# Two-layer retention and RWKV hybrid with gated feed-forward, prefill and decode

A Trainium2 kernel in Tile, and a series of changes to it. Each change is traced through the code, then its result is given.

The kernel runs `DEPTH` = 2 layers over 256 prefill positions and 8 decode positions, with eight retention heads, eight RWKV head pairs and a gated feed-forward part in each layer. `Stream` loads the weights by DMA and splits them into a high and a low part on the scalar and vector engines, and `proj` and `contract` accumulate three products per 128-block in an `st` bank of PSUM. Most other work is written as generators that `tick` resumes between those matmuls; they take one of five `pw` banks with `pget` and return it with `pput`. Python counters (`take`, `acq`, `rel`) and chains of one kind of task keep the issue order within the slots, while Tile adds the semaphores and gives a slot on only after the last access to its earlier tile. A root-mean-square norm is formed from `self.acc` and `self.sq` in `g_rstd`, which leaves the reciprocal root in `self.R`.

## The inputs

The reference program's inputs, by name, type and shape:

~~~text
x_prompt: float32 [1, 256, 2048]
x_sample: float32 [8, 1, 2048]
state_ret: float32 [2, 8, 8, 128, 128]
state_rwkv: float32 [2, 8, 16, 64, 64]
state_shift: float32 [2, 8, 2048]
w_in: float32 [2, 2048, 7456]
w_in_vres: float32 [1, 2048, 32]
mu_shift: float32 [2, 3360]
mu_shift_vres: float32 [1, 32]
ret_ln_w: float32 [2, 1024]
rwkv_w0: float32 [2, 1024]
rwkv_w_up: float32 [2, 64, 1024]
rwkv_a0: float32 [2, 1024]
rwkv_a_up: float32 [2, 64, 1024]
rwkv_g_up: float32 [2, 160, 1024]
rwkv_v0: float32 [1, 1024]
rwkv_v_up: float32 [1, 32, 1024]
rwkv_k_k: float32 [2, 1024]
rwkv_k_a: float32 [2, 1024]
rwkv_r_k: float32 [2, 16, 64]
rwkv_ln_w: float32 [2, 1024]
rwkv_ln_b: float32 [2, 1024]
w_out: float32 [2, 2048, 2048]
g_attn: float32 [2, 2048]
g_ffn: float32 [2, 2048]
w_gate: float32 [2, 2048, 5632]
w_up: float32 [2, 2048, 5632]
w_down: float32 [2, 5632, 2048]
g_final: float32 [2048]
~~~

## The kernel

This version passes the check below. Parts that the changes do not touch are left out, as marked.

~~~python
import math
from contextlib import ExitStack
import numpy as np
import concourse.bacc as bacc
import concourse.bass as bass
import concourse.tile as tile
from concourse import mybir
from concourse.bass_utils import run_bass_kernel_spmd
F32 = mybir.dt.float32
F32R = mybir.dt.float32r
AF = mybir.ActivationFunctionType
ALU = mybir.AluOpType
AX = mybir.AxisListType
PSUM = bass.MemoryType.PSUM
DRAM = bass.MemoryType.DRAM
P = 128
D = 2048
KB = D // P
SEQ = 256
NS = 8
T = SEQ + NS
TP = T + NS
DEPTH = 2
HR = 8
NP = 8
CW = 64
NC = SEQ // CW
WID = 1024
D_FF = 5632
FB = D_FF // P
FQ = 4
FBQ = FB // FQ
RET_COLS = 4096
R_DECAY, R_AAA, R_GATE, R_MV = 64, 64, 160, 32
PAST = 2048
RC = 8
RAW_BUFS = 4
CH = 4
HI_BUFS, LO_BUFS = 5, 4
AHEAD = 3
CAP = {"st": 3, "pw": 5, "qa": 2, "qb": 2, "qc": 2, "gy": 2, "blk": 27, "TM": 8, "y": 1, "mx": 1}
TA, RR, LV, UB, US, U2, DB = 4, 2, 2, 4, 5, 4, 5
NORM_EPS = 1e-6
RET_EPS = 1e-5
RWKV_EPS = 64e-5
KAPPA = 0.5 * math.exp(-0.5)
GAMMA = [1.0 - 2.0 ** (-5 - h) for h in range(HR)]
ORDER = [("p", 0), ("p", 1), ("p", 2), ("r", 0), ("p", 3), ("r", 1), ("p", 4), ("r", 2), ("p", 5), ("p", 6), ("r", 3), ("p", 7), ("r", 4), ("r", 5), ("r", 6), ("r", 7)]
W_OUT = ([0, 1, 2, 3], [8, 9, 10, 11, 4], [12, 13, 14, 15, 5, 6, 7])
SB = 16
VC = {}
# ... lines 52 to 57 left out
NV = _n
def bc(ap, axis, n):
    u = ap.unsqueeze(axis)
    s = list(u.shape)
    s[axis] = n
    return u.to_broadcast(s)
def aps(vals):
    for x in vals:
        if hasattr(x, "tensor") and hasattr(x, "free_size"):
            yield x
class Clock:
    LAT = 60
    def __init__(self):
        self.te = dict.fromkeys(("tensor", "vector", "scalar", "gpsimd", "sync"), 0.0)
        self.dma = 0.0
        self.w, self.r, self.rings = {}, {}, {}
        self.task = None
    @property
    def now(self):
        return self.te["tensor"]
    def tile(self, key, bufs, ap):
        ring = self.rings.setdefault(key, [])
        n = ap.tensor.name
        if len(ring) == bufs:
            old = ring.pop(0)
            self.r[n] = max(self.r.get(old, 0.0), self.w.get(old, 0.0))
        ring.append(n)
    def at(self, *vals):
        return max(self.w.get(x.tensor.name, 0.0) for x in vals)
    def cost(self, eng, op, out, size, ins):
        if eng == "tensor":
            if op == "transpose":
                return 110, 175
            return (0.4617 * size, 165) if out_is_r(ins) else (1.72 * max(size, 64), 175)
        if eng == "vector":
            return (size + 150) / 0.96, 0
        if eng == "scalar":
            return 210 + 0.833 * size, 0
        return (1220 if size <= 4 and op == "tensor_tensor" else 280 + 2.2 * size), 0
    def add(self, eng, op, a, kw):
        vals = list(a) + list(kw.values())
        out = kw["out"] if "out" in kw else a[0]
# ... lines 100 to 124 left out
def out_is_r(ins):
    return ins[0].dtype == F32R
class Watch:
    def __init__(self, eng, name, clock):
        self.eng, self.name, self.clock = eng, name, clock
    def __getattr__(self, op):
        f = getattr(self.eng, op)
        def g(*a, **kw):
            self.clock.add(self.name, op, a, kw)
            return f(*a, **kw)
        setattr(self, op, g)
        return g
class Core:
    def __init__(self, nc, clock):
        for n in clock.te:
            setattr(self, n, Watch(getattr(nc, n), n, clock))
class Pool:
    def __init__(self, pool, name, bufs, clock):
        self.pool, self.name, self.bufs, self.clock = pool, name, bufs, clock
    def tile(self, shape, dtype, name, tag=None, bufs=None):
        kw = {"tag": tag} if tag else {}
        if bufs:
            kw["bufs"] = bufs
        t = self.pool.tile(shape, dtype, name=name, **kw)
        self.clock.tile((self.name, tag or name), bufs or self.bufs, t)
        return t
class Stream:
    def __init__(self, nc, pools, src, ahead):
        self.nc, self.pools, self.src = nc, pools, src
        self.n = src.shape[0] * RC // CH
        self.raw, self.hi, self.lo = {}, {}, {}
        self.loaded = self.his = self.los = self.pos = 0
        self.ahead = ahead
    def load(self):
        w = self.pools[0].tile([P, RC, P], F32, name="w_raw")
        self.nc.sync.dma_start(out=w, in_=self.src[self.loaded])
        self.raw[self.loaded] = w
        self.loaded += 1
    def part(self, c):
        r, i = divmod(c, RC // CH)
        return self.raw[r][:, i * CH:(i + 1) * CH]
    def make_hi(self, c):
        while self.his <= min(c, self.n - 1):
            r = self.his // (RC // CH)
            while self.loaded < min(self.src.shape[0], r + RAW_BUFS - 1):
                self.load()
            h = self.hi[self.his] = self.pools[1].tile([P, CH, P], F32R, name="w_hi")
            self.nc.scalar.activation(out=h, in_=self.part(self.his), func=AF.Copy)
            self.his += 1
    def make_lo(self, c):
        while self.los <= min(c, self.n - 1):
            l = self.lo[self.los] = self.pools[2].tile([P, CH, P], F32R, name="w_lo")
            self.nc.vector.tensor_tensor(out=l, in0=self.part(self.los), in1=self.hi[self.los].bitcast(F32),
                                         op=ALU.subtract)
            self.los += 1
    def next(self):
        c, i = divmod(self.pos, CH)
        on = self.ahead > 0
        self.make_hi(c + self.ahead + (on and i > 0))
        self.make_lo(c + self.ahead - (on and i < 2))
        self.pos += 1
        return self.hi[c][:, i], self.lo[c][:, i]
EARLY = 150
GATE = 200
RANK = {"seq": 1, "levels": 2, "solve": 2, "pair": 3, "out": 3, "ret": 4, "rout": 4, "dec": 1, "state": 3, "upd": 6}
class Task:
    def __init__(self, gen, pos, kind):
        self.gen, self.pos, self.at, self.done = gen, pos, 0.0, False
        self.fin = self.step = 0.0
        self.held = []
        self.rank = RANK.get(kind, 0)
        self.slow = kind in ("state", "upd")
class Kern:
    def __init__(self, ctx, tc, a, o):
# ... lines 199 to 201 left out
        def pool(name, bufs=1, **kw):
            return Pool(ctx.enter_context(tc.tile_pool(name=name, bufs=bufs, **kw)), name, bufs, self.clock)
        self.const = pool("const")
        self.blk = pool("blk", bufs=CAP["blk"])
        self.st = pool("st", bufs=CAP["st"], space=PSUM)
        self.pw = pool("pw", space=PSUM)
        self.banks = list(range(CAP["pw"]))
        self.slots, self.slot_of = {t: list(range(CAP[t])) for t in ("qa", "qb", "qc", "gy")}, {}
        self.rp = pool("rp", bufs=2)
        self.sm = pool("sm", bufs=4)
        self.un = pool("un", bufs=3)
        self.de = pool("de", bufs=4)
        self.dr = pool("dr", bufs=2, space=DRAM)
        self.stream = Stream(nc, (pool("w_raw", RAW_BUFS), pool("w_hi", HI_BUFS), pool("w_lo", LO_BUFS)), a["ws"],
                             AHEAD)
        self.pre = []
        self.tasks, self.pos, self.used, self.last = [], 0, dict.fromkeys(CAP, 0), {}
        self.vf = self.dr.tile([NP, P, T], F32, name="vfirst", bufs=1)
    def spawn(self, gen, delay=1, kind=None, rank=None):
        t = Task(self.chain(kind, self.last.get(kind), gen) if kind else gen, self.pos + delay, kind or rank)
        if kind:
            self.last[kind] = t
        self.tasks.append(t)
        return t
    def chain(self, kind, prev, gen):
        while prev is not None and not prev.done:
            yield 1
        yield from gen
    def tick(self, idle=False):
        self.pos += 1
        ck = self.clock
# ... lines 233 to 249 left out
        if idle and not ran:
            later = [t.at for t in self.tasks if t.at > ck.now]
            ck.te["tensor"] = min(later) if later else ck.now + 100
    def need(self, *tasks):
        while not all(t.done for t in tasks):
            self.tick(True)
    def take(self, tag, n=1):
        while self.used[tag] + n > CAP[tag]:
            self.tick(True)
        self.used[tag] += n
    def wait(self, *tasks):
        while not all(t is None or t.done for t in tasks):
            yield 1
        at = max([0.0] + [t.fin for t in tasks if t is not None])
        if at > self.clock.now:
            yield (at,)
    def ready(self, tasks, i):
        while len(tasks) <= i or not tasks[i].done:
            yield 1
        if tasks[i].fin > self.clock.now:
            yield (tasks[i].fin,)
    def acq(self, tag, n=1):
        while self.used[tag] + n > CAP[tag]:
            yield 1
        self.used[tag] += n
    def rel(self, *tags):
        for t in tags:
            self.used[t] -= 1
    def own(self, tag, name):
        i = self.slots[tag].pop(0)
        t = self.rp.tile([P, T], F32, name=name, tag=f"{tag}{i}", bufs=1)
        self.slot_of[t.tensor.name] = i
        return t
    def give(self, tag, t):
        self.slots[tag].append(self.slot_of.pop(t.tensor.name))
        self.rel(tag)
    def pget(self):
        yield from self.acq("pw")
        i = self.banks.pop(0)
        self.clock.task.held.append(i)
        return self.pw.tile([P, 512], F32, name="pw", tag=f"pw{i}", bufs=1)
    def pput(self):
        self.rel("pw")
        self.banks.append(self.clock.task.held.pop())
    def early(self):
        nc, c = self.nc, self.const
        self.nkap = c.tile([P, 1], F32, name="c_nkap")
        nc.vector.memset(self.nkap, -KAPPA)
        self.warm = c.tile([P, 1], F32, name="c_warm")
        nc.scalar.activation(out=self.warm, in_=self.nkap, func=AF.Tanh)
        self.vec = c.tile([P, NV], F32, name="c_vec")
        self.hv = c.tile([P, 48], F32, name="c_hv")
        self.omu = c.tile([P, 27], F32, name="c_omu")
        self.hs = c.tile([P, KB, 9], F32, name="c_hs")
        self.hp = [None] * (KB // 2)
        self.x = [None] * KB
        self.hd = self.dr.tile([KB // 2, P, 2, T], F32, name="h_spill", bufs=1)
        self.ropeR = c.tile([P, 2, T], F32, name="c_ropeR")
        self.R = c.tile([P, TP], F32, name="c_R")
    def consts(self):
        nc, a, c = self.nc, self.a, self.const
        def load(name, shape):
            t = c.tile(shape, F32, name="c_" + name)
            nc.sync.dma_start(out=t, in_=a[name])
            return t
# ... lines 315 to 321 left out
        self.ones = c.tile([P, P], F32, name="c_ones")
        nc.vector.memset(self.ones, 1.0)
        self.nhalf = c.tile([P, 4], F32, name="c_nhalf")
        nc.vector.memset(self.nhalf, -0.5)
        nc.vector.memset(self.R[:, T:TP], 1.0)
        self.rms = c.tile([P, 3], F32, name="c_rms")
        nc.vector.memset(self.rms, 1.0)
        self.bd = []
        for nm in ("b", "k", "v"):
            t = c.tile([P, NC, P], F32, name="bd" + nm)
            nc.gpsimd.memset(t, 0.0)
            self.bd.append(t)
        self.rT = c.tile([P, 2, P], F32, name="c_rT")
        nc.gpsimd.memset(self.rT, 0.0)
        self.XA = [c.tile([P, T], F32, name=f"c_xa{i}") for i in range(3)]
        for t in self.XA:
            nc.gpsimd.memset(t, 0.0)
        self.mp = [c.tile([P, TP + 1], F32, name=f"mix_p{i}") for i in range(CAP["mx"])]
        for t in self.mp:
            nc.gpsimd.memset(t[:, 0:1], 0.0)
    def v(self, name, i, n=1):
        j = VC[name] + i
        return self.vec[:, j:j + n]
    def layer_consts(self, l):
# ... lines 346 to 352 left out
        ts(out=self.omu, in0=self.vec[:, 0:27], scalar1=-1.0, scalar2=1.0, op0=ALU.mult, op1=ALU.add)
        ts(out=hv[:, 0:24], in0=v("w0", 0, 24), scalar1=0.5, scalar2=None, op0=ALU.mult)
        ts(out=hv[:, 24:32], in0=v("k_k", 0, 8), scalar1=0.5, scalar2=None, op0=ALU.mult)
        ts(out=hv[:, 32:40], in0=v("k_a", 0, 8), scalar1=0.5, scalar2=None, op0=ALU.mult)
        ts(out=hv[:, 40:48], in0=hv[:, 32:40], scalar1=-1.0, scalar2=1.0, op0=ALU.mult, op1=ALU.add)
        ts(out=v("rlnw", 0, 8), in0=v("rlnw", 0, 8), scalar1=0.5, scalar2=None, op0=ALU.mult)
    def new_h(self, j):
        self.take("TM")
        self.hp[j] = self.rp.tile([P, 2, T], F32, name="h", tag="TM", bufs=8)
    def h(self, k):
        return self.hp[k // 2][:, k % 2]
    def block(self):
        yield from self.acq("blk")
        return self.blk.tile([P, 2, TP], F32R, name="blk")
    def proj(self, n, last=False):
        nc = self.nc
        self.take("st")
        ps = self.st.tile([P, 512], F32, name="st")[:, 0:n]
        for k in range(KB):
            if self.xt[k] is not None:
                self.need(self.xt[k])
                self.xt[k] = None
            hi, lo = self.stream.next()
            if self.pre:
                self.first_x()
            nc.tensor.matmul(ps, lhsT=hi, rhs=self.x[k][:, 0, 0:n], start=k == 0, stop=False)
            nc.tensor.matmul(ps, lhsT=hi, rhs=self.x[k][:, 1, 0:n], start=False, stop=False)
            nc.tensor.matmul(ps, lhsT=lo, rhs=self.x[k][:, 0, 0:n], start=False, stop=k == KB - 1)
            if last:
                self.rel("blk")
            self.tick()
        return ps
    def contract(self, ds, tasks, last=False):
        nc = self.nc
        self.take("st")
        ps = self.st.tile([P, 512], F32, name="st")[:, 0:T]
        n = len(ds)
        for k, d in enumerate(ds):
# ... lines 391 to 397 left out
            nc.tensor.matmul(ps, lhsT=hi, rhs=t[:, 0, 0:T], start=k == 0, stop=False)
            nc.tensor.matmul(ps, lhsT=hi, rhs=t[:, 1, 0:T], start=False, stop=False)
            nc.tensor.matmul(ps, lhsT=lo, rhs=t[:, 0, 0:T], start=False, stop=k == n - 1)
            if last:
                self.rel("blk")
            self.tick()
        return ps
    def g_mix(self, ps, mu, d, key, tag, rows=P, bufs=2):
        nc = self.nc
        yield from self.wait(self.t_rstd)
        yield from self.acq("mx")
        pt = self.mp.pop(0)
        nc.vector.tensor_tensor(out=pt[:, 1:TP + 1], in0=ps, in1=self.R, op=ALU.mult)
        self.rel("st")
        yield 3
        t = self.rp.tile([P, T], F32, name="mix_d", tag="md", bufs=1)
        nc.scalar.activation(out=t[:, 0:SEQ], in_=pt[:, 0:SEQ], func=AF.Copy, scale=self.vec[:, mu:mu + 1])
        nc.vector.tensor_scalar(out=t[:, SEQ:T], in0=pt[:, T + 1:TP + 1], scalar1=self.vec[:, mu:mu + 1], scalar2=None,
                                op0=ALU.mult)
        yield 3
        if tag in CAP:
            yield from self.acq(tag)
            out = self.own(tag, "mix_" + key)
        else:
            out = self.rp.tile([P, T], F32, name="mix_" + key, tag=tag, bufs=bufs)
        nc.vector.scalar_tensor_tensor(out=out[:rows], in0=pt[:rows, 1:T + 1], scalar=self.omu[:rows, mu:mu + 1],
                                       in1=t[:rows], op0=ALU.mult, op1=ALU.add)
        self.mp.append(pt)
        self.rel("mx")
        d[key] = out
    def g_lora(self, l, j, ps):
# ... lines 429 to 443 left out
        t2 = self.rp.tile([P, T], F32, name="lora_t2", tag="ta", bufs=TA)
# ... lines 445 to 447 left out
    def tr(self, out, in_, k=P):
        self.nc.tensor.transpose(out, in_, self.ident[:k, :k])
    def mms(self, out, pairs):
        for i, (lhsT, rhs) in enumerate(pairs):
            self.nc.tensor.matmul(out, lhsT=lhsT, rhs=rhs, start=i == 0, stop=i == len(pairs) - 1)
    def g_four(self, fn):
        ps = yield from self.pget()
        for c in range(NC):
            fn(ps[:, c * P:(c + 1) * P], c)
        yield 2
        return ps.rearrange("p (c q) -> p c q", c=NC)
    def g_pair(self, l, p, mix, lora, free, d, Y):
        nc, rp, un = self.nc, self.rp, self.un
        xwa, sg1, sgv = self.XA
        up = rp.tile([P, 3, P], F32, name="up", tag="up", bufs=1)
        nc.sync.dma_start(out=up, in_=self.a["up"][l, p, :, 0:3])
        vf = None
        if l > 0:
            vf = rp.tile([P, T], F32, name="vfl", tag="vf", bufs=1)
            nc.sync.dma_start(out=vf, in_=self.vf[p])
        yield 13
        yield from self.wait(*lora)
        psw = yield from self.pget()
        self.mms(psw[:, 0:T], [(up[:, 0], xwa)])
        yield 2
        tw = rp.tile([P, T], F32, name="tw", tag="tw", bufs=1)
# ... lines 474 to 478 left out
        ta = rp.tile([P, T], F32, name="ta", tag="ta", bufs=TA)
        nc.scalar.activation(out=ta, in_=psa[:, 0:T], func=AF.Tanh, scale=0.5, bias=self.a0h[:, p:p + 1])
        self.pput()
        cum = rp.tile([P, NC, CW + 1], F32, name="cum", tag="cum", bufs=1)
# ... lines 483 to 487 left out
        if l > 0:
# ... lines 489 to 491 left out
            tv = rp.tile([P, T], F32, name="tv", tag="ta", bufs=TA)
            nc.scalar.activation(out=tv, in_=ps[:, 0:T], func=AF.Tanh, scale=0.5, bias=self.v0h[:, p:p + 1])
            self.pput()
        km = rp.tile([P, T], F32, name="km", tag="km", bufs=1)
# ... lines 496 to 498 left out
        cf = rp.tile([P, NC, CW + 1], F32, name="cf", tag="cf")
        nc.scalar.activation(out=cf, in_=cum, func=AF.Exp, scale=-KAPPA)
        ic = rp.tile([P, NC, CW], F32, name="ic", tag="ic", bufs=1)
        nc.scalar.activation(out=ic, in_=cum[:, :, 1:CW + 1], func=AF.Exp, scale=KAPPA)
        def c4(ap):
            return ap[:, 0:SEQ].rearrange("p (c t) -> p c t", c=NC)
        def mm(lhsT, rhs):
            return lambda out, c: nc.tensor.matmul(out, lhsT=lhsT[:, c], rhs=rhs[:, c], start=True, stop=True)
        yield from self.ready(mix, 0)
        k = d["k"]
        sq = rp.tile([P, SEQ], F32, name="sqk", tag="ta", bufs=TA)
        nc.scalar.activation(out=sq, in_=k[:, 0:SEQ], func=AF.Square, scale=self.v("k_k", p))
        q1 = rp.tile([P, T], F32, name="q1", tag="ta", bufs=TA)
        nc.vector.scalar_tensor_tensor(out=q1, in0=ta, scalar=1.0, in1=k, op0=ALU.add, op1=ALU.mult)
        nc.gpsimd.tensor_tensor(out=km, in0=km, in1=k, op=ALU.mult)
        AR = rp.tile([P, NC, 2, CW], F32, name="AR", tag="AR")
# ... lines 515 to 528 left out
        dn = self.sm.tile([P, NC], F32, name="dn")
# ... lines 530 to 534 left out
        di = self.sm.tile([P, NC], F32, name="di")
# ... lines 536 to 539 left out
        rk = rp.tile([P, T], F32, name="rk", tag="ta", bufs=TA)
# ... lines 541 to 545 left out
        LA = rp.tile([P, NC, P], F32, name="LA", tag="LA")
# ... lines 547 to 553 left out
        KA = rp.tile([P, NC, P], F32, name="KA", tag="KA")
# ... lines 555 to 557 left out
        TM = [rp.tile([P, NC, P], F32, name=f"TM{i}", tag="TM", bufs=CAP["TM"]) for i in range(3)]
# ... lines 559 to 593 left out
        bv = rp.tile([P, T], F32, name="bv", tag="bv")
# ... lines 595 to 599 left out
        d["chain"] = self.spawn(self.g_chain(l, p, t_solve, sv, AR, cf, LA, KA, TM, bv, Y), 1)
    def g_chain(self, l, p, t_solve, sv, AR, cf, LA, KA, TM, bv, Y):
        t = self.spawn(self.g_levels(t_solve, sv, LA), 1, "levels")
        yield from self.wait(t)
        t = self.spawn(self.g_seq(l, p, sv, AR, cf, LA, KA, TM, bv, Y), 1, "seq")
        yield from self.wait(t)
    def masked(self, LA, i, tag, bufs):
        m = self.rp.tile([P, NC, P], F32, name="Lm", tag=tag, bufs=bufs)
        self.nc.gpsimd.tensor_tensor(
            out=m.rearrange("p c (a b) -> p c a b", a=2), in0=bc(LA[:, :, 0:CW], 2, 2),
            in1=bc(self.m_lv[:, i].rearrange("p (a b) -> p a b", a=2), 1, NC), op=ALU.mult)
        return m
    def g_levels(self, t_solve, sv, LA):
        nc, rp = self.nc, self.rp
        yield from self.wait(t_solve)
        Xc = sv["X"]
        X = rp.tile([P, NC, P], F32, name="X", tag="lv", bufs=LV)
        XT = rp.tile([P, NC, P], F32, name="XT", tag="XT", bufs=2)
        def mm(lhsT, rhs):
            return lambda out, c: nc.tensor.matmul(out, lhsT=lhsT[:, c], rhs=rhs[:, c], start=True, stop=True)
        m = self.masked(LA, 0, "lv", LV)
        for q, t in enumerate((X, XT)):
            eng = nc.gpsimd if q else nc.vector
            eng.tensor_tensor(out=t.rearrange("p c (b k) -> p c b k", k=SB), in0=bc(Xc[:, q], 2, P // SB),
                              in1=bc(self.m_b8, 1, NC), op=ALU.mult)
        yield 8
        for lev in range(2):
            ps = yield from self.g_four(mm(m, X))
            Pm = rp.tile([P, NC, P], F32, name="Pm", tag="lv", bufs=LV)
            nc.scalar.activation(out=Pm, in_=ps, func=AF.Copy)
            self.pput()
            if lev == 0:
                m = self.masked(LA, 1, "m1", 1)
            yield 5
            ps = yield from self.g_four(mm(Pm, XT))
            nc.vector.tensor_tensor(out=XT, in0=XT, in1=ps, op=ALU.subtract)
            self.pput()
            if lev == 0:
                X = rp.tile([P, NC, P], F32, name="X", tag="lv", bufs=LV)
                nc.vector.transpose(X.rearrange("p c q -> p (c q)"), XT.rearrange("p c q -> p (c q)"))
                yield 7
        sv["XT"] = XT
    def g_seq(self, l, p, sv, AR, cf, LA, KA, TM, bv, Y):
        nc, rp, un = self.nc, self.rp, self.un
        XT = sv["XT"]
        o = rp.tile([P, 2, P], F32, name="o", tag="o", bufs=2)
        S = None
        lo, hi = slice(0, 64), slice(64, 128)
        for c in range(NC):
            ar = AR[:, c].rearrange("p a b -> p (a b)")
            bT, kT, vT = (TM[i][:, c] for i in range(3))
            py = yield from self.pget()
            nc.tensor.matmul(py[:, 0:P], lhsT=KA[:, c], rhs=vT, start=True, stop=c == 0)
            if c > 0:
                nc.tensor.matmul(py[:, 0:P], lhsT=ar, rhs=S, start=False, stop=True)
            yield 1
            rT = self.rT[:, c % 2]
            nc.scalar.activation(out=rT[lo, lo], in_=py[lo, lo], func=AF.Copy, scale=-1.0)
            nc.scalar.activation(out=rT[hi, hi], in_=py[lo, hi], func=AF.Copy, scale=-1.0)
            oc = un.tile([P, P], F32, name="oc", tag="us", bufs=US)
            nc.scalar.activation(out=oc[hi], in_=py[hi, 0:P], func=AF.Copy)
            self.pput()
            ct = cf[:, c, CW:CW + 1]
            if c > 0:
                sc = un.tile([P, P], F32, name="Sc", tag="us", bufs=US)
                nc.scalar.activation(out=sc, in_=S, func=AF.Copy, scale=ct)
            pS = yield from self.pget()
            nc.tensor.matmul(pS[:, 0:P], lhsT=kT, rhs=vT, start=True, stop=False)
            yield (self.clock.at(rT),)
            pz = yield from self.pget()
            nc.tensor.matmul(pz[:, 0:P], lhsT=XT[:, c], rhs=rT, start=True, stop=True)
            yield 1
            Z = un.tile([P, P], F32, name="Z", tag="Z", bufs=2)
            nc.scalar.activation(out=Z, in_=pz[:, 0:P], func=AF.Copy)
            self.pput()
            yield 3
            nc.tensor.matmul(pS[:, 0:P], lhsT=bT, rhs=Z, start=False, stop=True)
            yield 1
            Sn = un.tile([P, P], F32, name="S", tag="S", bufs=2)
            if c == 0:
                nc.scalar.activation(out=Sn, in_=pS[:, 0:P], func=AF.Copy, scale=ct)
            else:
                nc.vector.scalar_tensor_tensor(out=Sn, in0=pS[:, 0:P], scalar=ct, in1=sc, op0=ALU.mult, op1=ALU.add)
            self.pput()
            S = Sn
            po = yield from self.pget()
            nc.tensor.matmul(po[:, 0:P], lhsT=LA[:, c], rhs=Z, start=True, stop=True)
            yield 1
            nc.vector.tensor_tensor(out=o[64 * (c % 2):64 * (c % 2) + 64, c // 2], in0=po[hi, 0:P], in1=oc[hi],
                                    op=ALU.add)
            self.pput()
            yield 2
        for hh in range(2):
            s = slice(64 * hh, 64 * hh + 64)
            nc.sync.dma_start(out=self.o["srp"][l, 2 * p + hh], in_=S[s, s])
        self.rel("TM", "TM", "TM")
        self.spawn(self.g_out(l, p, o, bv, Y), 1, "out")
    def g_out(self, l, p, o, bv, Y):
# ... lines 698 to 700 left out
        upg = rp.tile([P, 2, P], F32, name="upg", tag="upg", bufs=1)
# ... lines 702 to 710 left out
        y = rp.tile([P, SEQ], F32, name="y", tag="y", bufs=1)
# ... lines 712 to 733 left out
    def g_solve(self, LA, sv):
# ... lines 735 to 737 left out
        scr = self.dr.tile([NC, 2, CW, CW], F32, name="scr_l")
        nc.sync.dma_start(out=scr.rearrange("c h j i -> (h j) c i"), in_=LA[:, :, 0:CW])
        X = sm.tile([n, 2, SB, SB], F32, name="sv_x", bufs=1)
        nc.sync.dma_start(out=X[:, 0], in_=self.a["id16"])
        yield 6
        M = sm.tile([n, SB, SB], F32, name="sv_m", bufs=1)
# ... lines 744 to 748 left out
        for j in range(SB - 1):
            m = SB - 1 - j
            t = sm.tile([n, SB * SB // 4], F32, name="sv_t", bufs=2)
# ... lines 752 to 759 left out
        scx = self.dr.tile([2, n, SB, SB], F32, name="scr_x")
        nc.sync.dma_start(out=scx.rearrange("q n i c -> n q (i c)"), in_=X.rearrange("n q i c -> n q (i c)"))
        yield 6
        Xc = sm.tile([P, 2, NC, SB], F32, name="sv_c", bufs=2)
# ... lines 764 to 767 left out
    def g_norm(self, x, eps, rows=P, tag=None):
        nc, sm = self.nc, self.sm
        G, d = x.shape[1], x.shape[2]
        st = sm.tile([P, G, 6], F32, name="bst")
        mv = sm.tile([P, G, 2], F32, name="bmv")
# ... lines 773 to 777 left out
        ve = sm.tile([P, G], F32, name="bve")
        nc.vector.tensor_scalar(out=ve[:rows], in0=mv[:rows, :, 1], scalar1=eps, scalar2=None, op0=ALU.add)
        yield 8
        rs = sm.tile([P, G], F32, name="brs")
        nc.gpsimd.tensor_tensor(out=rs[:rows], in0=ve[:rows], in1=self.nhalf[:rows, 0:G], op=ALU.pow)
        yield 4
        on = self.un.tile([P, G, d], F32, name="on", tag=tag or "u", bufs=3 if tag == "onr" else 2 if tag else UB)
# ... lines 785 to 789 left out
    def g_rwkv_decode(self, l, pds):
# ... lines 791 to 793 left out
        scr = self.dr.tile([NS, NP, 2, 6, CW], F32, name="scr_dec")
        rows = 6 * NS
        for g in range(2):
            dt = de.tile([P, 4, P], F32, name="dec_t", tag="d", bufs=DB)
# ... lines 798 to 808 left out
        dv = de.tile([P, 6, CW], F32, name="dec_v", bufs=1)
# ... lines 810 to 812 left out
        t = sm.tile([P, CW], F32, name="dec_sq")
        nc.vector.tensor_tensor(out=t, in0=kr, in1=kr, op=ALU.mult)
        n2 = sm.tile([P, 1], F32, name="dec_n2", bufs=1)
        nc.vector.tensor_reduce(out=n2, in_=t, axis=AX.X, op=ALU.add)
        nc.vector.tensor_scalar(out=n2, in0=n2, scalar1=1e-24, scalar2=None, op0=ALU.max)
        ni = sm.tile([P, 1], F32, name="dec_ni")
        nc.vector.reciprocal(out=ni, in_=n2)
        kn = sm.tile([P, CW], F32, name="dec_kn", bufs=1)
        nc.vector.tensor_scalar(out=kn, in0=ka, scalar1=ni, scalar2=-1.0, op0=ALU.mult, op1=ALU.mult)
        wr = sm.tile([P, CW], F32, name="dec_wr", bufs=1)
        nc.vector.tensor_tensor(out=wr, in0=w, in1=r, op=ALU.mult)
        od = de.tile([P, CW], F32, name="dec_o", bufs=1)
        sa = sm.tile([P, CW], F32, name="dec_sa", bufs=1)
        VB = 8
        S = self.dec_load(l, 0)
        for j in range(CW // VB):
            js = slice(j * VB, j * VB + VB)
            yield (self.clock.at(S),)
            tm = de.tile([P, VB, CW], F32, name="dT", tag="d", bufs=DB)
# ... lines 832 to 838 left out
            S = nxt
        dd = sm.tile([P, 2], F32, name="dec_dd")
        for i, x in enumerate((kn, km)):
            t = sm.tile([P, CW], F32, name="dec_sq")
# ... lines 843 to 849 left out
        o2 = self.un.tile([P, 2, CW], F32, name="o2", tag="u", bufs=UB)
# ... lines 851 to 856 left out
        yd = sm.tile([P, NP, NS], F32, name="dec_y", bufs=1)
# ... lines 858 to 873 left out
    def dec_load(self, l, j):
        S = self.de.tile([P, 8, CW], F32, name="dS", tag="d", bufs=DB)
        self.nc.sync.dma_start(out=S, in_=self.a["s_rwkv"][l, :, 8 * j:8 * j + 8])
        return S
    def g_update(self, l):
        nc, de = self.nc, self.de
        w, v, km, sa, kn = self.upd
        VB = 8
        for j in range(CW // VB):
            js = slice(j * VB, j * VB + VB)
            S = de.tile([P, VB, CW], F32, name="uS", tag="d", bufs=DB)
# ... lines 885 to 888 left out
            for x, y in ((v, km), (sa, kn)):
                t = de.tile([P, VB, CW], F32, name="uT", tag="d", bufs=DB)
# ... lines 891 to 895 left out
    def put(self, Y, y):
        nc = self.nc
        nc.gpsimd.tensor_copy(out=Y[:, 0, SEQ:T], in_=y)
        nc.gpsimd.tensor_tensor(out=Y[:, 1, SEQ:T], in0=y, in1=Y[:, 0, SEQ:T].bitcast(F32), op=ALU.subtract)
    def g_rope(self, ps, d, key, tag):
        nc, rp = self.nc, self.rp
        yield from self.wait(self.t_rstd)
        sw = rp.tile([P, T], F32, name="rsw", tag="rr", bufs=RR)
        nc.scalar.activation(out=sw[0:64], in_=ps[64:128], func=AF.Copy)
# ... lines 905 to 914 left out
    def g_v(self, ps, d):
        yield from self.acq("qc")
        v = self.own("qc", "rv")
        self.nc.vector.tensor_tensor(out=v, in0=ps, in1=self.R[:, 0:T], op=ALU.mult)
        d["v"] = v
        d["v8"] = self.sm.tile([P, NS], F32, name="v8", bufs=6)
        self.nc.vector.tensor_tensor(out=d["v8"], in0=ps[:, SEQ:T], in1=self.R[:, SEQ:T], op=ALU.mult)
        self.rel("st")
        yield 1
    def g_gate(self, ps, d):
# ... lines 925 to 930 left out
        th = self.rp.tile([P, T], F32, name="rth", tag="rr", bufs=RR)
# ... lines 932 to 935 left out
    def g_ret_qk(self, l, h, d):
        nc = self.nc
        q, k = d["q"], d["k"]
        scr = self.dr.tile([NS, 2, P], F32, name="scr_qk", bufs=3)
# ... lines 940 to 944 left out
        qt = self.sm.tile([NS, 2 * P], F32, name="qkt", bufs=1)
# ... lines 946 to 951 left out
    def g_ret_state(self, l, h, d, scr):
# ... lines 953 to 955 left out
        def load(j, n):
            t = de.tile([P, 4, P], F32, name=n, tag="d", bufs=DB)
            if n == "rS":
                nc.sync.dma_start(out=t, in_=self.a["s_ret"][l, h, :, b4[j]])
            else:
                nc.sync.dma_start(out=t, in_=scr[b4[j], 1 if n == "rkb" else 0].unsqueeze(0).to_broadcast([P, 4, P]))
            return t
        kb, S, qb = load(0, "rkb"), load(0, "rS"), load(0, "rqb")
        for j in range(2):
# ... lines 965 to 975 left out
            if j == 0:
                S = load(1, "rS")
                yield 1
                qb = load(1, "rqb")
    def g_ret(self, l, h, d, tasks):
        nc, rp, un = self.nc, self.rp, self.un
        yield from self.wait(*tasks[:3])
        q, k, v = d["q"], d["k"], d["v"]
        self.spawn(self.g_ret_qk(l, h, d), 1, None, "ret")
# ... lines 985 to 990 left out
        sT = un.tile([P, 2, P], F32, name="rsT", tag="u2", bufs=U2)
# ... lines 992 to 1000 left out
        vt = un.tile([P, 2, P], F32, name="rvt", tag="u2", bufs=U2)
        nc.scalar.activation(out=vt, in_=pt[:, 0:2 * P].rearrange("p (a b) -> p a b", a=2), func=AF.Copy)
        kt = un.tile([P, 2, P], F32, name="rkt", tag="u2", bufs=U2)
# ... lines 1004 to 1012 left out
        kv = un.tile([P, P], F32, name="rkv", tag="u", bufs=UB)
        nc.scalar.activation(out=kv, in_=pk[:, 0:P], func=AF.Copy)
        yield 3
        sf = un.tile([P, P], F32, name="rsf", tag="u", bufs=UB)
# ... lines 1017 to 1030 left out
        yt = un.tile([P, 2, P], F32, name="ryt", tag="u2", bufs=U2)
        yi = un.tile([P, P], F32, name="ryi", tag="u", bufs=UB)
# ... lines 1033 to 1038 left out
        d["on"] = yield from self.g_norm(yt, RET_EPS, tag="onr")
    def g_ret_all(self, l, h, d, tasks, Y):
        yield from self.wait(self.spawn(self.g_ret(l, h, d, tasks), 1, "ret"))
        yield from self.wait(self.spawn(self.g_ret_out(l, h, d, tasks, Y), 1, "rout"))
    def g_ret_out(self, l, h, d, tasks, Y):
        nc, rp = self.nc, self.rp
# ... lines 1045 to 1047 left out
        for c in range(2):
            self.tr(pn[:, c * P:(c + 1) * P], on[:, c])
        yield from self.wait(*tasks)
        g = d["g"]
        nc.gpsimd.tensor_copy(out=self.rgd[:, h], in_=g[:, SEQ:T])
        yield 2
        yield from self.acq("y")
        y = rp.tile([P, SEQ], F32, name="ry", tag="y", bufs=1)
# ... lines 1056 to 1065 left out
    def g_ret_decode(self, l, h0, ds):
        nc, sm = self.nc, self.sm
        yield from self.wait(*[d["ret"] for d in ds])
        while not all("state" in d for d in ds):
            yield 1
        yield from self.wait(*[d["state"] for d in ds])
        yield 4
        n = 2 * NS
# ... lines 1074 to 1082 left out
        yd = sm.tile([P, 2, NS], F32, name="ret_y", bufs=2)
# ... lines 1084 to 1088 left out
        for h in range(2):
            self.put(self.Y[h0 + h]["b"], yd[:, h])
    def g_split(self, k, gname, add, after=None, first=False):
        nc = self.nc
        x = self.x[k] = yield from self.block()
# ... lines 1094 to 1107 left out
    def g_sumsq(self, k, add=None, keep=False, after=None):
        nc = self.nc
        if add is not None:
            add()
            yield 5
        if k == 0:
            self.acc = self.rp.tile([P, T], F32, name="acc", tag="acc", bufs=1)
            self.sq = []
            nc.scalar.activation(out=self.acc, in_=self.h(k), func=AF.Square)
        else:
            sq = self.rp.tile([P, T], F32, name="sq", tag="rr", bufs=RR)
            nc.scalar.activation(out=sq, in_=self.h(k), func=AF.Square)
            if k < KB - RR or add is None:
                yield 2
                nc.gpsimd.tensor_tensor(out=self.acc, in0=self.acc, in1=sq, op=ALU.add)
            else:
                self.sq.append(sq)
        if keep and k % 2 == 1:
            nc.gpsimd.tensor_copy(out=self.hs[:, k - 1:k + 1], in_=self.hp[k // 2][:, :, SEQ - 1:T])
        if after is not None:
            after()
    def g_rstd(self, tasks):
        nc = self.nc
        yield from self.wait(*tasks)
        yield 4
        ps = yield from self.pget()
        for c in range(3):
            n = min(P, T - c * P)
            self.mms(ps[:n, c:c + 1], [(t[:, c * P:c * P + n], self.ones[:, 0:1]) for t in [self.acc] + self.sq])
        yield 2
        ms = self.rms
        for c, (n, w) in ((0, (P, 2)), (2, (NS, 1))):
            nc.vector.tensor_scalar(out=ms[:n, c:c + w], in0=ps[:n, c:c + w], scalar1=1.0 / D, scalar2=NORM_EPS,
                                    op0=ALU.mult, op1=ALU.add)
        self.pput()
        yield 8
        rs = self.sm.tile([P, 3], F32, name="rs")
        nc.gpsimd.tensor_tensor(out=rs, in0=ms, in1=self.nhalf[:, 0:3], op=ALU.pow)
        yield 8
        pb = yield from self.pget()
        dgs = []
        for c in range(3):
            n = min(P, T - c * P)
            dg = self.un.tile([P, P], F32, name="dg", tag="u", bufs=UB)
            nc.vector.tensor_scalar(out=dg[:n, :n], in0=self.ident[:n, :n], scalar1=rs[:n, c:c + 1], scalar2=None,
                                    op0=ALU.mult)
            dgs.append(dg)
        yield 2
        for c in range(3):
            n = min(P, T - c * P)
            nc.tensor.matmul(pb[:, c * P:c * P + n], lhsT=self.ones[:n, :], rhs=dgs[c][:n, :n], start=True, stop=True)
        yield 3
        nc.scalar.activation(out=self.R[:, 0:T], in_=pb[:, 0:T], func=AF.Copy)
        self.pput()
    def g_attn_norm(self, l, tasks):
        nc = self.nc
        nc.sync.dma_start(out=self.ropeR, in_=self.a["rope"])
        yield from self.g_rstd(tasks)
        yield 2
        for i in range(2):
            nc.gpsimd.tensor_tensor(out=self.ropeR[:, i], in0=self.ropeR[:, i], in1=self.R[:, 0:T], op=ALU.mult)
        xs = self.sm.tile([P, KB, 9], F32, name="xs", bufs=1)
# ... lines 1170 to 1173 left out
    def first_x(self):
        nc, k = self.nc, self.pre.pop(0)
        self.take("blk")
        x = self.x[k] = self.blk.tile([P, 2, TP], F32R, name="blk")
# ... lines 1178 to 1183 left out
    def g_sumsq0(self, k):
        nc = self.nc
        if k < 2:
            t = self.rp.tile([P, T], F32, name="acc", tag="acc" if k == 0 else "ta", bufs=1 if k == 0 else TA)
            nc.scalar.activation(out=t, in_=self.h(k), func=AF.Square)
            if k == 0:
                self.acc, self.sq = t, []
            else:
                self.sq.append(t)
        else:
            sq = self.rp.tile([P, T], F32, name="sq", tag="rr", bufs=RR)
            nc.scalar.activation(out=sq, in_=self.h(k), func=AF.Square)
            yield 1
            acc, eng = (self.sq[0], nc.vector) if k % 3 else (self.acc, nc.gpsimd)
            eng.tensor_tensor(out=acc, in0=acc, in1=sq, op=ALU.add)
        yield 0
        if k % 2 == 1:
            nc.gpsimd.tensor_copy(out=self.hs[:, k - 1:k + 1], in_=self.hp[k // 2][:, :, SEQ - 1:T])
            self.rel("TM")
    def g_prev(self, k, split):
        nc = self.nc
        yield from self.wait(split)
        nc.vector.tensor_copy(out=self.x[k][:, 0, T:TP], in_=self.pv[:, k])
        nc.vector.tensor_tensor(out=self.x[k][:, 1, T:TP], in0=self.pv[:, k], in1=self.x[k][:, 0, T:TP].bitcast(F32),
                                op=ALU.subtract)
    def load_prev(self, l):
        self.pv = self.sm.tile([P, KB, NS], F32, name="pv", bufs=1)
        self.nc.sync.dma_start(out=self.pv, in_=self.a["shift"][l])
    def g_act(self, pg, pu, d):
        nc, rp = self.nc, self.rp
        yield from self.wait(self.t_rstd)
        yield from self.acq("gy")
        g = self.own("gy", "fg")
# ... lines 1217 to 1219 left out
        th = rp.tile([P, T], F32, name="fth", tag="rr", bufs=RR)
# ... lines 1221 to 1236 left out
    def run(self, k, f):
        yield 0
        while self.hp[k // 2] is None:
            yield 1
        yield (self.clock.at(self.hp[k // 2]),)
        f()
    def layer(self, l):
# ... lines 1244 to 1263 left out
        self.dec = self.de.tile([P, NP, 6, NS], F32, name="dec", bufs=1)
        self.dgb = self.de.tile([P, NP, 2, NS], F32, name="dgb", bufs=1)
        self.ryd = self.de.tile([P, HR, NS], F32, name="ryd", bufs=1)
        self.rgd = self.de.tile([P, HR, NS], F32, name="rgd", bufs=1)
# ... lines 1268 to 1275 left out
        for n, (kind, i) in enumerate(ORDER):
            end = n == len(ORDER) - 1
            d = {}
            if kind == "p":
                mix = []
                pds.append(d)
                t = self.spawn(self.g_pair(l, i, mix, lora, self.free(pds, i - 2), d, self.Y[8 + i]), 1, "pair")
                for nm, tag in (("k", "qb"), ("r", "qa"), ("v", "qc")):
                    ps = self.proj(TP, end and nm == "v")
                    mix.append(self.spawn(self.g_mix(ps, VC["mu_" + nm] + i, d, nm, tag), 1, "mix"))
                if i == NP - 1:
                    self.spawn(self.g_rwkv_decode(l, pds), 1, None, "dec")
            else:
                rds.append(d)
                d["dm"] = self.sm.tile([P, P], F32, name="dmask", bufs=3)
                nc.sync.dma_start(out=d["dm"], in_=self.a["dmask"][i])
                ts = [self.spawn(self.g_rope(self.proj(T), d, "q", "qa"))]
                ts.append(self.spawn(self.g_rope(self.proj(T), d, "k", "qb")))
                ts.append(self.spawn(self.g_v(self.proj(T), d)))
                ts.append(self.spawn(self.g_gate(self.proj(T, end), d)))
                d["ret"] = self.spawn(self.g_ret_all(l, i, d, ts, self.Y[i]))
                yt[i].append(d["ret"])
                if i % 2 == 1:
# ... lines 1299 to 1334 left out
    def g_load_h(self, l):
        for j in range(KB // 2):
            yield from self.acq("TM")
            t = self.rp.tile([P, 2, T], F32, name="h", tag="TM", bufs=CAP["TM"])
            self.nc.sync.dma_start(out=t, in_=self.a["x"][j] if l == 0 else self.hd[j])
            self.hp[j] = t
            yield 0
    def save_h(self, j):
        self.nc.sync.dma_start(out=self.hd[j], in_=self.hp[j])
        self.rel("TM")
    def free(self, pds, i):
        if i < 0:
            return
        while not pds[i].get("pre") or not pds[i]["chain"].done:
            yield 1
    def adder(self, k, ps):
        def f():
            h = self.h(k)
            self.nc.vector.tensor_tensor(out=h, in0=h, in1=ps, op=ALU.add)
            self.rel("st")
        return f
    def scale_h(self, k):
        self.nc.scalar.activation(out=self.h(k), in_=self.h(k), func=AF.Copy, scale=self.v("g_fin", k))
    def final(self):
        nc = self.nc
        t = self.spawn(self.g_rstd(list(self.xt)))
        self.need(t)
        for j in range(KB // 2):
            y = self.blk.tile([P, 2, TP], F32R, name="blk").bitcast(F32)[:, :, 0:T]
            eng = nc.gpsimd if j % 3 == 2 else nc.vector
            eng.tensor_tensor(out=y, in0=self.hp[j], in1=bc(self.R[:, 0:T], 1, 2), op=ALU.mult)
            nc.sync.dma_start(out=self.o["y"][j], in_=y)
        self.need(*self.tasks)
def body(tc, a, o):
    with ExitStack() as ctx:
        ctx.enter_context(tc.manual_schedule())
        K = Kern(ctx, tc, a, o)
        K.early()
        K.layer_consts(0)
        for l in range(DEPTH):
            K.layer(l)
        K.final()
def blocks(w, rows, cols):
    r0, nk = rows
    x = w[r0 * P:(r0 + nk) * P, cols[0]:cols[1]]
    if x.shape[1] < P:
        x = np.concatenate([x, np.zeros((x.shape[0], P - x.shape[1]), x.dtype)], axis=1)
    return x.reshape(nk, P, P)
# ... lines 1383 to 1417 left out
def shape_consts():
# ... lines 1419 to 1432 left out
    c["id16"] = np.tile(np.eye(SB, dtype=f32)[None], (32, 1, 1))
# ... lines 1434 to 1446 left out
    C = np.concatenate([cs, cs], axis=0)
    S = np.concatenate([-sn, sn], axis=0)
    c["rope"] = np.stack([C, S], axis=1).astype(f32)
    return {k: np.ascontiguousarray(v) for k, v in c.items()}
def fm(x, nb):
    return np.ascontiguousarray(x.reshape(nb, P).T)
# ... lines 1453 to 1458 left out
        def put(name, x, n):
            vec[l, :, VC[name]:VC[name] + n] = x.reshape(n, P).T
# ... lines 1461 to 1483 left out
    def cols(w):
        return w.reshape(w.shape[0], NP, P).transpose(1, 0, 2)
# ... lines 1486 to 1499 left out
OUTS = {"y": (KB // 2, P, 2, T), "stp": (DEPTH, HR, P, P), "srp": (DEPTH, 2 * NP, CW, CW), "shift": (DEPTH, P, KB, 9),
        "sts": (DEPTH, HR, P, NS, P), "srs": (DEPTH, P, CW, CW)}
def finish(r):
    c = np.ascontiguousarray
    y = r["y"].transpose(0, 2, 1, 3).reshape(D, T).T
    sh = r["shift"].transpose(0, 3, 2, 1).reshape(DEPTH, 9, D)
    return (c(y[:SEQ]).reshape(1, SEQ, D), c(y[SEQ:]).reshape(NS, 1, D), r["stp"].reshape(DEPTH, 1, HR, P, P),
            c(r["srp"].transpose(0, 1, 3, 2)).reshape(DEPTH, 1, 2 * NP, CW, CW), c(sh[:, 0:1]),
            c(r["sts"].transpose(0, 3, 1, 4, 2)), r["srs"].reshape(DEPTH, NS, 2 * NP, CW, CW), c(sh[:, 1:]))
def kernel(**inputs):
# ... lines 1510 to 1512 left out
    a = {n: nc.dram_tensor("in_" + n, x.shape, mybir.dt.from_np(x.dtype), kind="ExternalInput").ap()
         for n, x in arrays.items()}
    o = {n: nc.dram_tensor("out_" + n, s, F32, kind="ExternalOutput").ap() for n, s in OUTS.items()}
# ... lines 1516 to 1521 left out
~~~

## The check

Each version is built for the chip and then run in the instruction-level simulator with its race detector on. The run must end, and the outputs must be finite and agree with the reference within bounds. A version can fail by a data race (a PSUM bank conflict among them), a semaphore race, a deadlock, NaN or inf, wrong values, a read of memory that it has not written, or a refusal by the build. The simulator fills memory that was never written with NaN and refuses most reads of bytes that still belong to an earlier tile. Tile gives a tile its slot at its first write; tiles of one tag take their slots in the order in which the code first writes them, while other ready work may be reordered; a deadlock over slots is found when the kernel is built.

## Change 1, to the kernel above

~~~diff
--- before.py
+++ after.py
@@ -623,25 +623,20 @@
             eng.tensor_tensor(out=t.rearrange("p c (b k) -> p c b k", k=SB), in0=bc(Xc[:, q], 2, P // SB),
                               in1=bc(self.m_b8, 1, NC), op=ALU.mult)
         yield 8
-        for lev in range(2):
-            ps = yield from self.g_four(mm(m, X))
-            Pm = rp.tile([P, NC, P], F32, name="Pm", tag="lv", bufs=LV)
-            nc.scalar.activation(out=Pm, in_=ps, func=AF.Copy)
-            self.pput()
-            if lev == 0:
-                m = self.masked(LA, 1, "m1", 1)
-            yield 5
-            ps = yield from self.g_four(mm(Pm, XT))
-            nc.vector.tensor_tensor(out=XT, in0=XT, in1=ps, op=ALU.subtract)
-            self.pput()
-            if lev == 0:
-                X = rp.tile([P, NC, P], F32, name="X", tag="lv", bufs=LV)
-                nc.vector.transpose(X.rearrange("p c q -> p (c q)"), XT.rearrange("p c q -> p (c q)"))
-                yield 7
+        ps = yield from self.g_four(mm(m, X))
+        Pm = rp.tile([P, NC, P], F32, name="Pm", tag="lv", bufs=LV)
+        nc.scalar.activation(out=Pm, in_=ps, func=AF.Copy)
+        self.pput()
+        yield 5
+        ps = yield from self.g_four(mm(Pm, XT))
+        nc.vector.tensor_tensor(out=XT, in0=XT, in1=ps, op=ALU.subtract)
+        self.pput()
+        yield 4
         sv["XT"] = XT
     def g_seq(self, l, p, sv, AR, cf, LA, KA, TM, bv, Y):
         nc, rp, un = self.nc, self.rp, self.un
         XT = sv["XT"]
+        m1 = self.masked(LA, 1, "m1", 1)
         o = rp.tile([P, 2, P], F32, name="o", tag="o", bufs=2)
         S = None
         lo, hi = slice(0, 64), slice(64, 128)
@@ -668,6 +663,20 @@
             yield (self.clock.at(rT),)
             pz = yield from self.pget()
             nc.tensor.matmul(pz[:, 0:P], lhsT=XT[:, c], rhs=rT, start=True, stop=True)
+            yield 1
+            Z1 = un.tile([P, P], F32, name="Z1", tag="us", bufs=US)
+            nc.scalar.activation(out=Z1, in_=pz[:, 0:P], func=AF.Copy)
+            self.pput()
+            yield 3
+            pl = yield from self.pget()
+            nc.tensor.matmul(pl[:, 0:P], lhsT=m1[:, c], rhs=Z1, start=True, stop=True)
+            yield 1
+            r1 = un.tile([P, P], F32, name="r1", tag="us", bufs=US)
+            nc.vector.tensor_tensor(out=r1, in0=rT, in1=pl[:, 0:P], op=ALU.subtract)
+            self.pput()
+            yield 3
+            pz = yield from self.pget()
+            nc.tensor.matmul(pz[:, 0:P], lhsT=XT[:, c], rhs=r1, start=True, stop=True)
             yield 1
             Z = un.tile([P, P], F32, name="Z", tag="Z", bufs=2)
             nc.scalar.activation(out=Z, in_=pz[:, 0:P], func=AF.Copy)
~~~

The change takes the second level of the inverse out of `g_levels` and applies it per chunk in `g_seq`, through `m1`, `Z1` and `r1`. Two things are to be checked: whether the two products with `XT` and the one with `m1` give the same `Z` as the fully corrected `XT`, and whether the `us` ring keeps `oc` and `Sc` intact until their last reads.

A matmul gives `lhsT.T @ rhs`. The removed second pass formed `Pm = m1.T @ X` and subtracted `Pm.T @ XT`, which is `XT @ m1 @ XT` because `X` is the transpose of `XT`. `Z` was `(XT - XT @ m1 @ XT).T @ rT`. The new lines form `Z1 = XT.T @ rT`, `r1 = rT - m1.T @ Z1` and `Z = XT.T @ r1`, with `XT` as the first pass leaves it. Multiplied out, both are `XT.T @ rT - XT.T @ m1.T @ XT.T @ rT`.

A chunk with `c > 0` writes four `us` tiles, `oc`, `sc`, `Z1` and `r1`, and `US` is 5. `sc` is read last for `Sn` and `oc` in the add into `o`; both reads are issued before the next chunk writes its first `us` tile, so a reused slot waits only for earlier work.

The single `m1` slot is now written only in `g_seq`. Tasks of kind "seq" are chained, so the next mask is issued after chunk 3's `pl`. `pput` returns the newest bank, so `pS` stays held beneath `pz` and `pl`.

Verdict: it passes the check.

Result: the version passed the check.

## Change 2, on top of change 1

~~~diff
--- before.py
+++ after.py
@@ -205,7 +205,7 @@
         self.blk = pool("blk", bufs=CAP["blk"])
         self.st = pool("st", bufs=CAP["st"], space=PSUM)
         self.pw = pool("pw", space=PSUM)
-        self.banks = list(range(CAP["pw"]))
+        self.banks, self.spare = list(range(CAP["pw"])), {}
         self.slots, self.slot_of = {t: list(range(CAP[t])) for t in ("qa", "qb", "qc", "gy")}, {}
         self.rp = pool("rp", bufs=2)
         self.sm = pool("sm", bufs=4)
@@ -364,10 +364,16 @@
     def block(self):
         yield from self.acq("blk")
         return self.blk.tile([P, 2, TP], F32R, name="blk")
-    def proj(self, n, last=False):
+    def proj(self, n, last=False, spare=False):
         nc = self.nc
-        self.take("st")
-        ps = self.st.tile([P, 512], F32, name="st")[:, 0:n]
+        if spare:
+            self.take("pw")
+            i = self.banks.pop()
+            ps = self.pw.tile([P, 512], F32, name="pw", tag=f"pw{i}", bufs=1)[:, 0:n]
+            self.spare[ps.tensor.name] = i
+        else:
+            self.take("st")
+            ps = self.st.tile([P, 512], F32, name="st")[:, 0:n]
         for k in range(KB):
             if self.xt[k] is not None:
                 self.need(self.xt[k])
@@ -408,7 +414,11 @@
         yield from self.acq("mx")
         pt = self.mp.pop(0)
         nc.vector.tensor_tensor(out=pt[:, 1:TP + 1], in0=ps, in1=self.R, op=ALU.mult)
-        self.rel("st")
+        if ps.tensor.name in self.spare:
+            self.banks.append(self.spare.pop(ps.tensor.name))
+            self.rel("pw")
+        else:
+            self.rel("st")
         yield 3
         t = self.rp.tile([P, T], F32, name="mix_d", tag="md", bufs=1)
         nc.scalar.activation(out=t[:, 0:SEQ], in_=pt[:, 0:SEQ], func=AF.Copy, scale=self.vec[:, mu:mu + 1])
@@ -1126,7 +1136,9 @@
         else:
             sq = self.rp.tile([P, T], F32, name="sq", tag="rr", bufs=RR)
             nc.scalar.activation(out=sq, in_=self.h(k), func=AF.Square)
-            if k < KB - RR or add is None:
+            if k == KB - 1:
+                self.sq_end = sq
+            elif k < KB - RR or add is None:
                 yield 2
                 nc.gpsimd.tensor_tensor(out=self.acc, in0=self.acc, in1=sq, op=ALU.add)
             else:
@@ -1202,9 +1214,12 @@
         else:
             sq = self.rp.tile([P, T], F32, name="sq", tag="rr", bufs=RR)
             nc.scalar.activation(out=sq, in_=self.h(k), func=AF.Square)
-            yield 1
-            acc, eng = (self.sq[0], nc.vector) if k % 3 else (self.acc, nc.gpsimd)
-            eng.tensor_tensor(out=acc, in0=acc, in1=sq, op=ALU.add)
+            if k < KB - 1:
+                yield 1
+                acc, eng = (self.sq[0], nc.vector) if k % 3 else (self.acc, nc.gpsimd)
+                eng.tensor_tensor(out=acc, in0=acc, in1=sq, op=ALU.add)
+            else:
+                self.sq_end = sq
         yield 0
         if k % 2 == 1:
             nc.gpsimd.tensor_copy(out=self.hs[:, k - 1:k + 1], in_=self.hp[k // 2][:, :, SEQ - 1:T])
@@ -1290,7 +1305,7 @@
                 pds.append(d)
                 t = self.spawn(self.g_pair(l, i, mix, lora, self.free(pds, i - 2), d, self.Y[8 + i]), 1, "pair")
                 for nm, tag in (("k", "qb"), ("r", "qa"), ("v", "qc")):
-                    ps = self.proj(TP, end and nm == "v")
+                    ps = self.proj(TP, end and nm == "v", l == 0 and n == 0 and nm != "v")
                     mix.append(self.spawn(self.g_mix(ps, VC["mu_" + nm] + i, d, nm, tag), 1, "mix"))
                 if i == NP - 1:
                     self.spawn(self.g_rwkv_decode(l, pds), 1, None, "dec")
~~~

The change lets two `proj` calls of layer 0 use `pw` banks that `g_mix` returns, and stores the last square in `self.sq_end` in `g_sumsq` and `g_sumsq0`. Two things are to be checked: whether each bank in `self.spare` is returned exactly once, after its last read, and whether the sum in `g_rstd` includes the square of block `KB - 1`.

The condition `l == 0 and n == 0 and nm != "v"` holds for two `proj` calls, k and r of the first pair. Each counts one `pw` bank with `take("pw")`, pops it from `self.banks` and records it under `ps.tensor.name`. Each `ps` goes to one `g_mix`, whose only read of it is the `tensor_tensor` into `pt`; after that line `self.spare.pop` removes the entry, the bank is appended and `rel("pw")` is called. Each bank comes back once, and its tag has `bufs=1`, so the next tile there waits for that read.

`g_rstd` is that of the version it starts from and sums over `[self.acc] + self.sq`. In `g_sumsq0` block 0 becomes `self.acc`, block 1 `self.sq[0]`, blocks 2 to 14 are added to one of them, and block 15 goes to `self.sq_end`. In `g_sumsq` block 15 goes there too. Each sum holds 15 of `KB` = 16 squares and is still divided by `D` = 2048. The mean square is too small, `self.R` is too large in every norm, and all scaled activations are wrong.

Verdict: it gives wrong values.

Result: the version gave wrong values.

~~~text
output 0 (1, 256, 2048): relative error 6.414e-02 (under 2e-2 is asked for); farthest at (0, 225, 1458): 5.529455184936523 for 3.1636109352111816
output 1 (8, 1, 2048): relative error 6.707e-02 (under 2e-2 is asked for); farthest at (0, 0, 1218): 9.941500663757324 for 7.965048789978027
output 2 (2, 1, 8, 128, 128): relative error 7.564e-02 (under 2e-2 is asked for); farthest at (1, 0, 6, 41, 121): 5.46761417388916 for 4.9684672355651855
output 3 (2, 1, 16, 64, 64): relative error 7.477e-02 (under 2e-2 is asked for); farthest at (0, 0, 7, 49, 27): 12.686007499694824 for 11.874322891235352
output 4 (2, 1, 2048): relative error 4.030e-02 (under 2e-2 is asked for); farthest at (1, 0, 1818): 2.6531267166137695 for 2.495680332183838
[cut]
~~~

## Change 3, to the kernel above

~~~diff
--- before.py
+++ after.py
@@ -642,6 +642,7 @@
     def g_seq(self, l, p, sv, AR, cf, LA, KA, TM, bv, Y):
         nc, rp, un = self.nc, self.rp, self.un
         XT = sv["XT"]
+        m1 = self.masked(LA, 1, "m1", 1)
         o = rp.tile([P, 2, P], F32, name="o", tag="o", bufs=2)
         S = None
         lo, hi = slice(0, 64), slice(64, 128)
@@ -668,6 +669,20 @@
             yield (self.clock.at(rT),)
             pz = yield from self.pget()
             nc.tensor.matmul(pz[:, 0:P], lhsT=XT[:, c], rhs=rT, start=True, stop=True)
+            yield 1
+            Z1 = un.tile([P, P], F32, name="Z1", tag="us", bufs=US)
+            nc.scalar.activation(out=Z1, in_=pz[:, 0:P], func=AF.Copy)
+            self.pput()
+            yield 3
+            pl = yield from self.pget()
+            nc.tensor.matmul(pl[:, 0:P], lhsT=m1[:, c], rhs=Z1, start=True, stop=True)
+            yield 1
+            r1 = un.tile([P, P], F32, name="r1", tag="us", bufs=US)
+            nc.vector.tensor_tensor(out=r1, in0=rT, in1=pl[:, 0:P], op=ALU.subtract)
+            self.pput()
+            yield 3
+            pz = yield from self.pget()
+            nc.tensor.matmul(pz[:, 0:P], lhsT=XT[:, c], rhs=r1, start=True, stop=True)
             yield 1
             Z = un.tile([P, P], F32, name="Z", tag="Z", bufs=2)
             nc.scalar.activation(out=Z, in_=pz[:, 0:P], func=AF.Copy)
~~~

The change adds to each chunk of `g_seq` a correction through `m1`, `Z1` and `r1` and a second product with `XT`, and leaves `g_levels` as it is. Two things are to be checked: whether the level that `m1` masks enters `Z` exactly once, and whether the single `m1` slot can serve both `g_levels` and `g_seq` of successive pairs.

`g_levels` still runs `lev` 1 and subtracts the `m1` product from `XT`. In `g_seq`, `Z1` is `XT.T @ rT` with that finished `XT`; `r1` then subtracts `m1.T @ Z1` and `XT` is applied again. The level enters `Z` twice, which would give wrong values. Slots are settled at build, before any value exists.

Tag `m1` has `bufs=1` and two writers. `g_seq` of pair p writes its mask at its start and reads it last in chunk 3's `pl` matmul. Kind "levels" is chained only to "levels" and "seq" only to "seq", and `g_seq` yields many times per chunk, so nothing printed keeps `g_levels` of pair p+1 from being issued between those chunks.

Its `masked(LA, 1, "m1", 1)` then waits for the one slot, and its `lev` 1 matmul `mm(m, X)` waits for that mask. `body` runs inside `tc.manual_schedule()`, which makes each engine issue its instructions in the order written, so chunk 3's `pl` stands behind that matmul. The mask waits for the slot, the slot for `pl`, `pl` for the matmul, and the matmul for the mask.

Verdict: it deadlocks.

Result: the version deadlocked.

~~~text
DeadlockException: Deadlock detected!
Tile Lm_21254 (needed by I-21255, InstTensorTensor from kernel.py::134) is waiting for a slot of tag 'm1' of pool 'rp' (bufs=1); all of that tag's slots are held by Lm_20917.
Tile w_raw_21411 (needed by I-21412, InstDMACopy from kernel.py::134) is waiting for a slot of tag 'w_raw' (without tag= or offset=, a tile's tag is its name) of pool 'w_raw' (bufs=4); all of that tag's slots are held by w_raw_21162, w_raw_21217, w_raw_21293, w_raw_21353.
If the tiles on a line above must be live at the same time, raise bufs= for their tag or give some of them another tag.
  line 1531, in kernel: with tile.TileContext(nc) as tc:
~~~
